# A change to a kernel

A Trainium2 kernel in raw Bass. Each change is traced through the code before it is run; then its result is given, and at the end why.

## The inputs

From the reference program:

~~~python
D_MODEL = 1024
BATCH = 1
SEQ = 256
DEPTH = 2
N_HEADS = 16
HEAD_DIM = D_MODEL // N_HEADS
N_KV_GROUPS = 4
HEADS_PER_GROUP = N_HEADS // N_KV_GROUPS
N_BRANCH = 3
CMP_LEN = 32
CMP_STRIDE = 16
CMP_HIDDEN = 4 * HEAD_DIM
SLC_LEN = 64
SLC_TOP_N = 16
WINDOW = 512
Q_BLOCK = 64
D_FF = 2816
CONV_WIDTH = 3
RMS_EPS = 1e-6
NEG_INF = -1e30
FORCE_SCORE = 1e30
GRID_W = 64
CTX_LEN = 256
N_MIXERS = 3
Q_BLOCK_2 = 128
ROPE_BASE = 10000.0
NORM_EPS = 1e-6
DIFF_DH = 64
DIFF_HEADS = D_MODEL // (2 * DIFF_DH)
GQA_DH = 128
GQA_HEADS = D_MODEL // GQA_DH
GQA_KV_HEADS = max(GQA_HEADS // 4, 1)
GQA_GROUP = GQA_HEADS // GQA_KV_HEADS
GLA_HEADS = 4
GLA_DK = D_MODEL // 2
GLA_DV = D_MODEL
GLA_DK_H = GLA_DK // GLA_HEADS
GLA_DV_H = GLA_DV // GLA_HEADS
GLA_GATE_RANK = 16
GLA_TAU = 16.0
GLA_CHUNK = 64
FFN_HIDDEN = ((8 * D_MODEL // 3 + 255) // 256) * 256
N_A = len(range(0, DEPTH, N_MIXERS))
N_B = len(range(1, DEPTH, N_MIXERS))
N_C = len(range(2, DEPTH, N_MIXERS))
def setup_inputs(seed=0):
    out = dict(first_inputs(seed))
    for name, value in second_inputs(seed + 1).items():
        if name != "x":
            out[name + "_2"] = value
    return out
def setup_inputs(seed=0):
    import zlib
    import numpy as np
    out = dict(_drawn_inputs(seed))
    spreads = {}
    factors = {'ada_b': 2.814,
     'kv_norm_g': 3.07,
     'kv_ada_b': 8.0,
     'cmp_pos': 3.199,
     'ada_b_2': 5.0,
     'norm1_g_2': 8.0,
     'norm2_g_2': 8.0,
     'diff_q_norm_2': 8.0,
     'diff_k_norm_2': 8.0,
     'diff_lambda_q1_2': 64.0,
     'diff_lambda_k1_2': 64.0,
     'diff_lambda_q2_2': 8.0,
     'diff_lambda_k2_2': 8.0,
     'diff_subln_2': 8.0,
     'gqa_q_norm_2': 8.0,
     'gqa_k_norm_2': 8.0}
    for name, (base, spread) in spreads.items():
        noise = np.random.default_rng([zlib.crc32(name.encode()), seed]).standard_normal(out[name].shape)
        drawn = base * np.exp(spread * noise) if base else spread * noise
        out[name] = jnp.asarray(drawn.astype(out[name].dtype))
    for name, factor in factors.items():
        out[name] = (out[name] * factor).astype(out[name].dtype)
    return out
~~~

## The kernel

This version passes the check below. Parts that the changes do not touch are left out, as marked.

~~~python
from contextlib import ExitStack, contextmanager
import concourse.bass as bass
import numpy as np
from concourse import mybir
F32 = mybir.dt.float32
F32R = mybir.dt.float32r
ALU = mybir.AluOpType
ACT = mybir.ActivationFunctionType
AX_X = mybir.AxisListType.X
P = 128
D = 1024
KC = D // P
SEQ = 256
FF = 2816
FC = FF // P
UNIT = 2048
WCOL = UNIT // KC
RING = 3
ADA_RING = 2
EPS = 1e-6
DH = 64
HEADS = 16
GROUPS = 4
R = HEADS // GROUPS
CMP_LEN, CMP_STRIDE = 32, 16
N_CMP = (SEQ - CMP_LEN) // CMP_STRIDE + 1
NB = GROUPS * N_CMP
MASKED = -1e30
GELU_SCALE = (2.0 / np.pi) ** 0.5
# ... lines 30 to 32 left out
VEC_UNITS = 4
FIRST = 2 * VEC_UNITS
CMP_AT = 14
# ... lines 36 to 41 left out
    def done(self, ins, sem, label=None, by=1):
        ins.then_inc(sem, by)
        self.now[sem.name] = self.now.get(sem.name, 0) + by
        if label is not None:
            assert label not in self.marks, label
            self.marks[label] = self.now[sem.name]
    def at(self, label):
        return 1 if self.known is None else self.known[label]
def trace(nc, t, io, out, stop):
    ctx = ExitStack()
    with ctx:
        def sb(name, shape, dt=F32):
            return ctx.enter_context(nc.sbuf_tensor(name, shape, dt))
        def sem(name):
            return ctx.enter_context(nc.semaphore(name))
# ... lines 57 to 59 left out
        ada = sb("ada", [P, ADA_RING, UNIT])
# ... lines 61 to 63 left out
        mid = sb("mid", [P, FC * 512])
        silu_t = sb("silu_t", [P, 2, 512])
        gate_b = sb("gate_b", [P, 2, D])
        diag = sb("diag", [P, 2, 512])
        ident = sb("ident", [P, P])
        ones = sb("ones", [P, P])
        cols = sb("cols", [P, 512])
        modv = sb("modv", [P, 32, 16])
        modc = sb("modc", [P, 3, 16])
        ada_row = sb("ada_row", [P, 512])
# ... lines 74 to 78 left out
        astat = sb("astat", [P, 2, 8, 4])
        bank_all = ctx.enter_context(nc.psum_tensor("bank", [P, 8, 512], F32))
        bank = [bank_all[:, i, :] for i in range(8)]
        norm_s = sb("norm_s", [P, 8, 8])
        q_scale = sb("q_scale", [P, KC])
        w_landed = [sem(f"w_landed{i}") for i in range(RING)]
        ada_landed = [sem(f"ada_landed{i}") for i in range(ADA_RING)]
        hi_done = sem("hi_done")
# ... lines 87 to 92 stand in the diff
        ada_col = sem("ada_col")
        acc_s = sem("acc_s")
        part_done = [sem(f"part_done{i}") for i in range(3)]
        silu_done = sem("silu_done")
        mid_done = sem("mid_done")
        mhi_done = sem("mhi_done")
        mlo_done = sem("mlo_done")
        rows_landed = sem("rows_landed")
        x_landed = sem("x_landed")
        late_landed = sem("late_landed")
        tables_landed = sem("tables_landed")
        lam_landed = sem("lam_landed")
        pe_s = sem("pe_s")
        dve_s = sem("dve_s")
        act_s = sem("act_s")
        pool_s = sem("pool_s")
        stored = sem("stored")
        class Sub:
            pass
        col_at = {}
# ... lines 113 to 133 left out
        def rv(v):
            return v if v < CMP_AT else v + 1
# ... lines 136 to 139 left out
        def ring_free(n):
            m = n // VEC_UNITS
            v = m if m < CMP_AT else m - 1
            if m != CMP_AT and v in made_by_dve(m + 1):
                return acc_s, 8 * len(made_by_dve(m)) + 2 * (n % VEC_UNITS) + 2
            return ada_used, n + 1 - VEC_UNITS * len(made_by_dve(m))
# ... lines 146 to 171 left out
        def add(kind, w_in, w_out, T, nvec, v0, g_pre, g_post, weight, steps, parts, bsteps, Td=None):
# ... lines 173 to 186 left out
        subs = []
# ... lines 188 to 199 left out
        subs = subs[:stop]
        def x_mark(si, tt):
            prev = si - 1
# ... lines 203 to 232 left out
        for J in range(len(nsa_jobs) + 7):
            if 0 <= J - 2 < len(nsa_jobs):
                nsa_slots += [("t", J - 2, kt) for kt in range((nsa_jobs[J - 2][3] + P - 1) // P)]
            if J >= 6 and (J - 6) % 3 == 2:
# ... lines 237 to 242 stand in the diff
            return 2.0 ** (-8.0 * (g * R + r + 1) / HEADS)
        flat_gate = gate_b[:, :, :].rearrange("p c d -> p (c d)")
        flat_diag = diag[:, :, :].rearrange("p h d -> p (h d)")
        flat_ada = ada[:, :, :].rearrange("p s n -> p (s n)")
# ... lines 247 to 250 left out
        flat_astat = astat[:, :, :, :].rearrange("p b k r -> p (b k r)")
        class Wide:
# ... lines 253 to 277 left out
            def tables(w, n):
                k = 0 if n < 4 else 1
                return (flat_gate[:, k * 1024:k * 1024 + 512], flat_gate[:, k * 1024 + 512:k * 1024 + 1024],
                        flat_diag[:, 512 + k * 256:768 + k * 256])
# ... lines 282 to 287 stand in the diff
        lam_in = mid[:, 10240:10496].rearrange("p (k d) -> p k d", k=4)
        acc = gate_b[:, 1, :]
        NEG_LAM = stat[:, 30:31]
# ... lines 291 to 330 left out
        def lo_mark(s, k, c=None):
            if s["T"] == 256:
                return (f"s{s['n']}", "lo", group_of(s, k, 1), 1)
            return (f"s{s['n']}", "lo", k, 1 if c is None else c)
# ... lines 335 to 345 left out
        at = [KEEP]
# ... lines 347 to 353 left out
        kcT = keep(NB)
        vc = keep(GROUPS * DH)
        dist = keep(2, 256).rearrange("p (t s) -> p t s", t=2)
        dist_c = keep(2, N_CMP).rearrange("p (t s) -> p t s", t=2)
# ... lines 358 to 367 stand in the diff
                  silu_t[:, :, :].rearrange("p h d -> p (h d)"))]
        o_sum = [mid[:, o:o + 256] for o in (5120, 5376)]
        o_add = [mid[:, o:o + 256] for o in (9700, 9956)]
# ... lines 371 to 379 left out
        def _(sp):
            def load_unit(u, src, k, i=None, per=0, n=None):
                s = u % RING
                if u >= RING or i is not None:
                    sp.wait_ge(lo_done, u - RING + 1 + (0 if i is None else i * per))
                dst = stage[:, s, 0:k * (n or UNIT // k)].rearrange("p (k n) -> p k n", k=k)
                sp.dma_start(dst, src).then_inc(w_landed[s], 16)
            def load_vec(v, src, j, half, i=None):
                for q in (2 * half, 2 * half + 1):
                    n = rv(v) * VEC_UNITS + q
                    s = n % ADA_RING
                    if v == subs[7]["v"] and i is None:
                        sp.wait_ge(pe_s, t.at(("ada", "free")))
# ... lines 393 to 400 left out
                    sp.dma_start(ada[:, s, :].rearrange("p (k n) -> p k n", k=2), a).then_inc(ada_landed[s], 16)
# ... lines 402 to 406 left out
            for at, rows, flat in pieces:
                done = 0
                while done < rows:
# ... lines 410 to 412 left out
                    sp.dma_start(diag[r:r + k, 0, c:c + P], flat[done:done + k, :]).then_inc(rows_landed, 16)
# ... lines 414 to 416 left out
            sp.dma_start(xs[:, 0:2, :], io["x"][0].rearrange("(t p) d -> p t d", p=P)).then_inc(x_landed, 16)
            for n in range(FIRST):
                src, j = ada_src(n // VEC_UNITS)
                q = n % VEC_UNITS
                a = src[q * 2 * P:(q + 1) * 2 * P, j * D:(j + 1) * D].rearrange("(k p) n -> p k n", p=P)
                sp.dma_start(ada_first[n].rearrange("p (k n) -> p k n", k=2), a).then_inc(first_landed[n], 16)
            for k in range(RING):
# ... lines 424 to 436 stand in the diff
                sp.wait_ge(pe_s, t.at((f"s{prev['n']}", "gate", prev["Td"] // 256 - 1, 1)))
                for k in range(2):
                    sp.dma_start(flat_diag[:, k * 256:k * 256 + 2 * w.dh].rearrange("p (t d) -> p t d", t=2),
                                 w.rope[k].rearrange("(t p) d -> p t d", p=P)).then_inc(tables_landed, 16)
                for k in range(2):
                    src = io[w.norms[k]][0].partition_broadcast(P).unsqueeze(1).broadcast_to([P, w.hh, w.dh])
                    sp.dma_start(flat_diag[:, 512 + k * 256:768 + k * 256].rearrange("p (h d) -> p h d", d=w.dh),
                                 src).then_inc(tables_landed, 16)
                if w.diff:
                    for k, name in enumerate(("q1", "k1", "q2", "k2")):
                        sp.dma_start(lam_in[:, k, :], io[f"diff_lambda_{name}_2"][0].partition_broadcast(P)).then_inc(lam_landed, 16)
# ... lines 448 to 456 left out
            for s in subs:
                u = s["u"]
                if s["kind"] == "ffn":
                    first = ada_src(s["v"])
                    later = ada_src(s["v"] + 1) if s["nvec"] > 1 else (None, 0)
                    def block3(k0, i):
                        for k in range(3):
                            c0 = k * WCOL if i is None else i * (3 * WCOL) + k * WCOL
                            c1 = FF + k * WCOL if i is None else i * (3 * WCOL) + (FF + k * WCOL)
                            if i is not None or u + 2 * k >= RING:
# ... lines 467 to 474 stand in the diff
                    for_steps(sp, s, block3)
                    for k in (9, 10):
                        load_unit(u + 2 * k, col_unit(s["w_in"], k * WCOL), KC)
# ... lines 478 to 481 left out
                elif s["kind"] == "conv":
                    sp.dma_start(w2[:, :, :], io["cmp_w2"].rearrange("k (h p) d -> p (k h) d", p=P)).then_inc(late_landed, 16)
                    sp.dma_start(xs[:, 2:4, :], io["ctx_2"][0].rearrange("(t p) d -> p t d", p=P)).then_inc(late_landed, 16)
# ... lines 485 to 492 left out
                elif s["kind"] in ("kv", "nsa", "diff", "gqa"):
                    if s["kind"] in ("diff", "gqa"):
                        load_tables(s)
                    for k in range(s["units"]):
                        if s["kind"] == "nsa" and k == 4:
# ... lines 498 to 507 stand in the diff
                            for half in range(2):
                                load_vec(s["v"] + k, *ada_src(s["v"] + k), half)
            for tt in range(2):
                sp.wait_ge(dve_s, t.at(x_mark(len(subs), tt)))
                sp.dma_start(out[0, tt * P:(tt + 1) * P, :], xs[:, tt, :]).then_inc(stored, 16)
            sp.wait_ge(stored, 32)
        @block.gpsimd
        def _(pool):
# ... lines 516 to 554 left out
            def lo_pair(s, k, c):
# ... lines 556 to 558 left out
                dst = h_at(h_lo, s, k, 2 * c, 2).rearrange("p (t c) -> p t c", t=2)
# ... lines 560 to 568 left out
                    t.done(g.tensor_tensor(o_sum[k % 2], o_sum[k % 2], o_add[c % 2], ALU.add), pool_s, (tag, "add", c))
# ... lines 570 to 582 left out
        def _(act):
# ... lines 584 to 717 left out
            def table(func):
# ... lines 719 to 722 left out
                else:
                    act.wait_ge(pool_s, t.at("ident"))
                t.done(a.activation(stat[:, 26:27], ident[:, 0:1], func), act_s, ("table", n))
            def gate(s, tag, c):
                for h in range(2):
                    act.wait_ge(pe_s, t.at((tag, "gate", c, h)))
                    t.done(a.copy(gate_b[:, c, h * 512:(h + 1) * 512], gate_bank(s, h)[:, :]), act_s, (tag, "gateb", c, h))
            def kv_act(s, tag):
                u = s["u"]
                for n in range(6):
# ... lines 733 to 736 left out
                    if n in (2, 4):
                        for q in range(2):
                            act.wait_ge(*unit_part(s, tag, n, q))
                            for src in range(2):
                                for dst in range(2):
                                    ins = a.copy(kT[64 * dst:64 * dst + 64, n // 2 - 1, 2 * q + src, :],
                                                 bank[2 * (n % 2) + q][64 * src:64 * src + 64, 0:256])
                            t.done(ins, act_s, (tag, "ev", n, q))
# ... lines 745 to 756 stand in the diff
                for n in range(4):
                    split(u + n + AHEAD)
                    for q in range(2):
                        act.wait_ge(*unit_part(s, tag, n, q))
                        t.done(a.activation(qT[:, 2 * n + q, :], bank[2 * (n % 2) + q][:, 0:256], ACT.Copy,
                                            scale=q_scale[:, 2 * n + q:2 * n + q + 1]), act_s, (tag, "ev", n, q))
# ... lines 763 to 766 left out
                for J in range(len(jobs) + 3):
                    if J < len(jobs):
                        g, tt, br, nk = jobs[J]
                        pr = probs[J % 4]
                        act.wait_ge(dve_s, t.at((tag, "bias", J)))
                        if br == 0:
                            ins = a.activation(pr[:, :, 0:nk], pr[:, :, 0:nk], ACT.Exp, scale=-1.0)
                        else:
                            for r in range(R):
                                ins = a.activation(pr[:, r, 0:nk], pr[:, r, 0:nk], ACT.Exp, scale=-1.0,
                                                   bias=n_stat(J, 0)[:, r:r + 1], accum_out=n_stat(J, 1)[:, r:r + 1])
# ... lines 778 to 790 left out
            def wide_act(s, tag):
# ... lines 792 to 795 left out
                for n in range(s["units"] + 1):
                    if n < s["units"]:
# ... lines 798 to 800 left out
                        for half in halves:
                            act.wait_ge(*unit_part(s, tag, n, half == halves[-1]))
                            b = w.out_bank(n, half)[:, :]
                            if n < w.nk:
                                if 2 <= n:
                                    act.wait_ge(pe_s, t.at((tag, "ut", n - 2)))
                                dst = w.nat(n)[:, half * 512:(half + 1) * 512]
                            else:
                                c0 = (n - w.nk) * WCOL
                                dst = w.v[:, 2 * half:2 * half + 2, c0:c0 + WCOL]
                                b = b.rearrange("p (k c) -> p k c", k=2)
                            t.done(a.copy(dst, b), act_s, (tag, "ev", n, half))
                        if n < w.nk:
                            if n:
                                act.wait_ge(dve_s, t.at((tag, "rsum", n - 1)))
                            act.wait_ge(act_s, t.at((tag, "ev", n, halves[-1])))
# ... lines 817 to 821 left out
                    if 0 <= i < w.nk:
                        act.wait_ge(pe_s, t.at((tag, "ut", i)))
                        for c in range(2):
                            k = w.tiles(i) * P
                            if w.diff and i == 0 and c == 0:
                                act.wait_ge(*ring_free(rv(s["v"] - 1) * VEC_UNITS + 3))
# ... lines 828 to 833 left out
            def diff_act(s, tag, w):
                jobs = diff_jobs
                for J in range(len(jobs) + 3):
                    if J < len(jobs):
# ... lines 838 to 848 stand in the diff
                        nk = (4 - jobs[i][2]) * P
                        act.wait_ge(pe_s, t.at((tag, "jt", i)))
                        t.done(a.copy(aT_d[i % 2][:, 0:nk], bank[4 + i % 2][:, 0:nk]), act_s, (tag, "evT", i))
                    if 0 <= J - 3 and jobs[J - 3][1] == 3:
                        h = jobs[J - 3][0]
                        act.wait_ge(pe_s, t.at((tag, "pv", J - 3)))
                        t.done(a.copy(w.qT[:, h, :], bank[6 + h % 2][:, :]), act_s, (tag, "evO", h))
                        act.wait_ge(act_s, t.at((tag, "evO", h)))
                        if h >= 2:
# ... lines 858 to 864 stand in the diff
                    t.done(a.activation(mid[:, h * 512:(h + 1) * 512], bank[h % 4][:, :], ACT.Copy, scale=SUBLN), act_s, (tag, "evo", h))
                    if h == 3:
                        mid_split(s, 0)
                t.marks[(tag, "o")] = t.now["act_s"]
                gate(s, tag, 1)
            def gqa_act(s, tag, w):
                jobs = gqa_jobs
                for J in range(len(jobs) + 3):
                    if J < len(jobs):
                        b = J % 2
                        act.wait_ge(dve_s, t.at((tag, "neg", J)))
                        if J >= 2:
                            act.wait_ge(pe_s, t.at((tag, "jt", J - 2)))
                        t.done(a.activation(probs_g[b], bank[b][:, :], ACT.Exp, bias=astat[:, b, 1, 0:1],
                                            accum_out=astat[:, b, 2, 0:1]), act_s, (tag, "exp", J))
                    if 0 <= J - 2 < len(jobs):
                        i = J - 2
                        act.wait_ge(pe_s, t.at((tag, "jt", i)))
# ... lines 883 to 890 left out
            act.wait_ge(dve_s, t.at("cols"))
# ... lines 892 to 896 left out
            for si, s in enumerate(subs):
# ... lines 898 to 904 left out
                if s["kind"] == "ffn":
                    def step(j, i=None):
# ... lines 907 to 909 left out
                        for q in range(2):
# ... lines 911 to 913 left out
                                act.wait_ge(w_used, u + 2 * j + 1 + ci)
                            if c + 2 * j + q >= 2 or i is not None:
# ... lines 916 to 921 stand in the diff
                        mid_split(s, 0)
                    step(10)
                elif s["kind"] == "conv":
# ... lines 925 to 954 left out
        def _(dve):
# ... lines 956 to 1126 left out
            def gate(s, tag, st):
                if st == 0:
                    dve.wait_ge(ada_col, rv(mv(s, 2)) + 1)
# ... lines 1130 to 1135 left out
                for h in range(2):
                    if st:
                        dve.wait_ge(pe_s, t.at((tag, "gate", st - 1, h)))
# ... lines 1139 to 1141 left out
            def kv_dve(s, tag):
                u = s["u"]
                for n in range(6):
# ... lines 1145 to 1148 left out
                    if n < 2:
                        for q in range(2):
                            dve.wait_ge(*unit_part(s, tag, n, q))
                            for src in range(2):
                                b = bank[2 * (n % 2) + q][64 * src:64 * src + 64, 0:256]
# ... lines 1154 to 1178 stand in the diff
                    split(u + n + AHEAD)
                dve.wait_ge(pool_s, t.at(("distances", 1)))
                dve.wait_ge(act_s, t.at((tag, "gexp")))
# ... lines 1182 to 1189 left out
                for J in range(len(jobs) + 8):
                    if 0 <= J - 4 < len(jobs):
# ... lines 1192 to 1197 left out
                        if br == 1:
                            dst = o_sum[k % 2]
                            if k >= 2:
                                dve.wait_ge(pe_s, t.at((tag, "slot", nsa_slot["f", k - 2, 0])))
                        else:
                            dst = o_add[c % 2]
# ... lines 1204 to 1224 left out
                            t.done(v.tensor_tensor(pr[:, :, 0:nk], pr[:, :, 0:nk], least, ALU.subtract), dve_s, (tag, "bias", J))
# ... lines 1226 to 1238 left out
                        t.done(v.tensor_tensor(n_stat(i, 4), n_stat(i, 3), gate_, ALU.mult), dve_s, (tag, "coef", i))
# ... lines 1240 to 1324 left out
            def diff_dve(s, tag, w):
                jobs = diff_jobs
                def osum(h):
                    dve.wait_ge(act_s, t.at((tag, "osq", h)))
                    t.done(v.reduce_sum(ada_row[:, 4 * h:4 * h + 4], silu_t[:, h % 2, :].rearrange("p (t d) -> p t d", t=4), AX_X), dve_s, (tag, "osum", h))
                for J in range(len(jobs) + 1):
                    if J < len(jobs):
# ... lines 1332 to 1359 stand in the diff
                for h in range(8):
                    o = w.qT[:, h, :].rearrange("p (t d) -> p t d", t=4)
                    rs = ada_row[:, 96 + 4 * h:100 + 4 * h].unsqueeze(2).broadcast_to([P, 4, P])
                    t.done(v.tensor_tensor(o, o, rs, ALU.mult), dve_s, (tag, "on", h))
                gate(s, tag, 1)
            def gqa_dve(s, tag, w):
                jobs = gqa_jobs
                for J in range(len(jobs) + 1):
# ... lines 1368 to 1372 left out
                        t.done(v.tensor_scalar(astat[:, b, 1, 0:1], astat[:, b, 0, 0:1], -1.0, None, ALU.mult), dve_s, (tag, "neg", J))
                    if 0 <= J - 1:
# ... lines 1375 to 1378 left out
                        dve.wait_ge(dve_s, t.at((tag, "inv", i)))
# ... lines 1380 to 1387 left out
            t.done(v.tensor_copy(cols[:, 0:ncol], bank[0][:, 0:ncol]), dve_s, "cols")
# ... lines 1389 to 1393 left out
            for si, s in enumerate(subs):
# ... lines 1395 to 1404 left out
                if s["kind"] == "ffn":
                    def step(j, i=None):
# ... lines 1407 to 1410 left out
                        for q in range(2):
# ... lines 1412 to 1416 left out
                                dve.wait_ge(w_used, u + 2 * j + 2 + k)
                            o = (2 * j + q) * T if i is None else i * (6 * T) + (2 * j + q) * T
                            v.tensor_tensor(mid[:, bass.ds(o, T)], silu_t[:, q, 0:T], bank[2 + q][:, 0:T], ALU.mult).then_inc(mid_done, 1)
# ... lines 1420 to 1430 stand in the diff
                            vec_col(s["v"], i)
                    for_steps(dve, s, block3)
# ... lines 1433 to 1442 left out
                elif s["kind"] == "conv":
                    w0 = col_at["a_conv"]
                    for j in range(4):
# ... lines 1446 to 1454 left out
                        for q in range(2):
                            n = c + 2 * j + q
                            k = 2 * j + q
                            cs, vp = silu_t[:, q, 0:256], conv_t[:, q, 0:258]
# ... lines 1459 to 1517 left out
        def _(pe):
# ... lines 1519 to 1663 left out
            def rows_product(s, tag, dst, slot, tt, width, first):
# ... lines 1665 to 1667 left out
                for k in ks:
                    if first:
                        if lo_second(s, k, 0):
                            pe.wait_ge(dve_s, t.at((f"s{s['n']}", "lo", 4, 0)))
                        pe.wait_ge(pool_s, t.at(lo_mark(s, k, tt // 2 if T == 512 else None)))
# ... lines 1673 to 1678 left out
            def kv_pe(s, tag):
                u, T = s["u"], s["T"]
                for n in range(6):
                    pe.wait_ge(lo_done, u + n + 1)
                    if n == 1:
                        pe.wait_ge(ada_col, rv(subs[s["n"] - 1]["v"] + 4) + 1)
                    for q in range(2):
                        if n >= 2 and not (n in (3, 5) and q):
                            eng, who = (dve_s, n - 2) if n < 4 else (act_s, n - 2)
                            if (n - 2) % 2 == 0 or n - 2 == 1 or q == 0:
                                pe.wait_ge(eng, t.at((tag, "ev", who, q)))
# ... lines 1690 to 1693 left out
                        else:
                            ins = cols_product(s, bank[2 * (n % 2) + q], (u + n) % RING, q, n == 0 and q == 0)
                            if q:
# ... lines 1697 to 1717 stand in the diff
                        m.matmul(bank[6 + half][64 * half:64 * half + 64, 0:NB], w2[:, hc, :], gT[:, hc, 0:NB],
# ... lines 1719 to 1728 stand in the diff
                    pe.wait_ge(lo_done, u + n + 1)
                    for q in range(2):
                        if n >= 2:
                            pe.wait_ge(act_s, t.at((tag, "ev", n - 2, q)))
# ... lines 1733 to 1738 left out
                pe.wait_ge(act_s, t.at((tag, "ev", 2, 0)))
# ... lines 1740 to 1742 left out
                pe.wait_ge(act_s, t.at((tag, "ev", 3, 1)))
# ... lines 1744 to 1802 left out
            def wide_pe(s, tag):
# ... lines 1804 to 1834 left out
                for k in (n - 1, n):
                    pe.wait_ge(act_s, t.at((tag, "ev", k, 1)))
                pe.wait_ge(act_s, t.at((tag, "evu", w.nk - 1)))
                jobs = diff_jobs if w.diff else gqa_jobs
                for J in range(len(jobs) + 3):
# ... lines 1840 to 1849 left out
                        else:
                            ins = m.matmul(bank[b][:, :], w.qT[:, h, tt * P:(tt + 1) * P], w.kT[:, h // 4, :], start=True, stop=True)
                        t.done(ins, pe_s, (tag, "s", J))
# ... lines 1853 to 1859 stand in the diff
                        for kt in range(4 - k0):
                            ins = m.transpose(dst[:, kt * P:(kt + 1) * P], src[:, kt * P:(kt + 1) * P], ident[:, :])
                        t.done(ins, pe_s, (tag, "jt", i))
# ... lines 1863 to 1907 left out
            for si, s in enumerate(subs):
# ... lines 1909 to 1931 left out
                if s["kind"] == "ffn":
                    def block3(j0, i):
                        for j in range(3):
                            first = i is None and j == 0
# ... lines 1936 to 1942 stand in the diff
                            up_step(j, i, 2, (0, 2), first, also)
                        if has_vec(s, i) and not s["dv"]:
                            vec_sum(s["v"], i)
                    for_steps(pe, s, block3)
                    also = {}
# ... lines 1948 to 1954 left out
                elif s["kind"] == "conv":
                    v0, v1 = s["v"], s["v"] + 1
                    def early_gate():
                        pe.wait_ge(ada_col, rv(v1) + 1)
# ... lines 1959 to 1988 left out
NAMES = ["x", "c", "ada_w", "ada_b", "norm_g", "ffn_w_in", "ffn_w_out", "a_w_in", "a_conv", "a_w_out", "kv_norm_g",
# ... lines 1990 to 1997 left out
    inv = np.float32(10000.0) ** (-np.arange(0, half, 2, dtype=np.float32) / np.float32(half))
# ... lines 1999 to 2002 left out
    io = {n: nc.dram_tensor(f"in_{n}", shapes[n], F32, kind="ExternalInput").ap() for n in NAMES + ["rope64", "rope128"]}
# ... lines 2004 to 2017 left out
~~~

## The check

Each version is built for the chip and then run in the instruction-level simulator with its race detector on. The run must end, and the outputs must be finite and agree with the reference within bounds. A version can fail by a data race, a semaphore race, a deadlock, NaN or inf, wrong values, a read of memory that it has not written, or a refusal by the build. The simulator fills memory that was never written with NaN and refuses most reads of bytes that still belong to an earlier tile. The race detector takes semaphore waits and drains, with what follows from them, as order. Queue order serves between TensorE's matmuls and transposes, except in the row-tile case below; on another engine it does not order a compute instruction's write after an earlier compute instruction's read, whatever the distance. It also counts as data races, when nothing orders them, two engines on one PSUM bank and 32-partition quadrant, reads included; two matmuls from different row tiles of one tiling mode into one bank and quadrant; and two Pool instructions in which different Q7 cores both read or both write the same 16 partitions, the cores being counted from each operand's start partition. A wait on an engine's compute instruction covers its earlier compute instructions. Most reads of SBUF or PSUM bytes last written under another tensor's name are refused, padding included.

## Change 1, to the kernel above

~~~diff
--- before.py
+++ after.py
@@ -87,6 +87,7 @@
         lo_done = sem("lo_done")
         w_used = sem("w_used")
         first_landed = [sem(f"first_landed{n}") for n in range(FIRST)]
+        cmp_landed = sem("cmp_landed")
         ada_used = sem("ada_used")
         ada_rowed = sem("ada_rowed")
         ada_sum = sem("ada_sum")
@@ -237,6 +238,8 @@
                 nsa_slots.append(("f", (J - 6) // 3, 0))
         nsa_slot = {x: n for n, x in enumerate(nsa_slots)}
         nsa_vec = {2 + 2 * n: (n // 2, n % 2) for n in range(12)}
+        def after_kv(s):
+            return s["n"] > 0 and subs[s["n"] - 1]["kind"] == "kv"
         def last_slot(i):
             return nsa_slot["t", i, (nsa_jobs[i][3] + P - 1) // P - 1]
         def slope(g, r):
@@ -282,6 +285,15 @@
         diff_jobs = [(h, tt, 0 if tt < 2 else 2) for h in range(8) for tt in range(4)]
         gqa_jobs = [(h, tt, 0) for h in range(8) for tt in range(2)]
         probs_d = [[mid[:, 8192 + b * D + m_ * 512:8192 + b * D + (m_ + 1) * 512] for m_ in range(2)] for b in range(2)]
+        probs_d += [[gate_b[:, b, m_ * 512:(m_ + 1) * 512] for m_ in range(2)] for b in range(2)]
+        def d_max(J, m_=slice(0, 2)):
+            return flat_astat[:, J % 4 * 8:J % 4 * 8 + 2][:, m_]
+        def d_coef(J):
+            return flat_astat[:, J % 4 * 8 + 2:J % 4 * 8 + 3]
+        def d_inv(J):
+            return flat_astat[:, J % 4 * 8 + 3:J % 4 * 8 + 4]
+        def d_den(J, m_):
+            return ada_row[:, 128 + 2 * J + m_:129 + 2 * J + m_]
         aT_d = [mid[:, 10240 + b * 512:10240 + (b + 1) * 512] for b in range(2)]
         probs_g = [mid[:, 6144 + b * 512:6144 + (b + 1) * 512] for b in range(2)]
         pT_g = [mid[:, 7168 + b * 512:7168 + (b + 1) * 512] for b in range(2)]
@@ -358,10 +370,20 @@
         seen_c = keep(2, N_CMP).rearrange("p (t s) -> p t s", t=2)
         kc2 = mid[:, 0:2 * GROUPS * 272].rearrange("p (k g t) -> p k g t", k=2, g=GROUPS)
         blk = mid[:, 2176:2176 + 2 * 16 * NB].rearrange("p (k c n) -> p k c n", k=2, c=16)
-        hx = silu_t[:, 0, 0:4 * NB].rearrange("p (h n) -> p h n", h=2)
-        hx2 = silu_t[:, 0, 256:256 + 4 * NB].rearrange("p (h n) -> p h n", h=2)
-        hx3 = silu_t[:, 1, 0:4 * NB].rearrange("p (h n) -> p h n", h=2)
-        gT = silu_t[:, 1, 256:256 + 4 * NB].rearrange("p (h n) -> p h n", h=2)
+        hx, hx2, hx3, hg = (flat_diag[:, k * 256:(k + 1) * 256] for k in range(4))
+        gT = hx2.rearrange("p (h n) -> p h n", h=2)
+        def blk_in(kv, c):
+            o = 2176 + (kv * 16 + c) * NB
+            return mid[:, o:o + 64]
+        def cmp_places(q, kv):
+            if q == 0:
+                return [(ada[:, kv, :], slice(0, 8), ada_landed[kv])]
+            if kv == 0:
+                return [(flat_gate, slice(0, 8), ada_landed[0])]
+            return [(silu_t[:, :, :].rearrange("p h d -> p (h d)"), slice(0, 4), cmp_landed), (flat_diag, slice(4, 8), ada_landed[1])]
+        def cmp_weight(q, kv, c):
+            dst, cs, _ = [x for x in cmp_places(q, kv) if x[1].start <= c < x[1].stop][0]
+            return dst[:, (c - cs.start) * 256:(c - cs.start + 1) * 256]
         qT = mid[:, 2048:4096].rearrange("p (c t) -> p c t", c=KC)
         probs = [a.rearrange("p (r s) -> p r s", r=R) for a in
                  (gate_b[:, 0, :], gate_b[:, 1, :], diag[:, :, :].rearrange("p h d -> p (h d)"),
@@ -424,13 +446,17 @@
                 if k == 2:
                     sp.wait_ge(ada_used, 4)
                 load_unit(k, subs[0]["w_in"][:, k % 2 * FF + k // 2 * WCOL:k % 2 * FF + (k // 2 + 1) * WCOL].rearrange("(k p) n -> p k n", p=P), KC)
-            def load_cmp(kv):
+            def load_cmp(prev, s):
+                for n in (CMP_AT * VEC_UNITS, CMP_AT * VEC_UNITS + 1):
+                    sp.wait_ge(*ring_free(n - ADA_RING))
+                sp.wait_ge(dve_s, t.at((f"s{prev['n']}", "x", 1, 1)))
+                sp.wait_ge(pe_s, t.at((f"s{prev['n']}", "gate", 0, 1)))
+                sp.wait_ge(act_s, t.at((f"s{s['n']}", "xss", 1, 1)))
                 for q in range(2):
-                    n = CMP_AT * VEC_UNITS + 2 * kv + q
-                    sp.wait_ge(*ring_free(n - ADA_RING))
-                    src = io["cmp_w1"][kv][q * D:(q + 1) * D, :].rearrange("(c p) h -> p c h", p=P)
-                    sp.dma_start(ada[:, n % ADA_RING, :].rearrange("p (c h) -> p c h", c=KC), src).then_inc(ada_landed[n % ADA_RING], 16)
-            cmp_late = []
+                    for kv in range(2):
+                        for dst, c, sem_ in cmp_places(q, kv):
+                            src = io["cmp_w1"][kv][q * D + c.start * P:q * D + c.stop * P, :].rearrange("(c p) h -> p c h", p=P)
+                            sp.dma_start(dst.rearrange("p (c h) -> p c h", h=256), src).then_inc(sem_, 16)
             def load_tables(s):
                 w = Wide(s)
                 prev = subs[s["n"] - 1]
@@ -467,8 +493,6 @@
                                 load_unit(u + 2 * k, col_unit(s["w_in"], c0), KC, i, 6)
                             if i is not None or u + 2 * k + 1 >= RING:
                                 load_unit(u + 2 * k + 1, col_unit(s["w_in"], c1), KC, i, 6)
-                            if i is None and cmp_late:
-                                load_cmp(cmp_late.pop())
                             if k != (1 if s["dv"] else 2) and has_vec(s, i):
                                 src, j0 = first if i is None else (later[0], later[1] - 1)
                                 load_vec(s["v"], src, j0, min(k, 1), i)
@@ -498,10 +522,9 @@
                             load_unit(u + k, s["w_in"][:, D:D + 48].rearrange("(k p) n -> p k n", p=P), KC, n=48)
                         else:
                             load_unit(u + k, col_unit(s["w_in"], k * WCOL), KC)
-                    if s["kind"] == "kv":
-                        load_cmp(0)
-                        cmp_late.append(1)
-                    else:
+                        if s["kind"] == "kv" and k == 2:
+                            load_cmp(subs[s["n"] - 1], s)
+                    if s["kind"] != "kv":
                         b_units(s, u + s["units"])
                     if s["kind"] == "nsa":
                         for k in range(s["nvec"]):
@@ -745,12 +768,18 @@
                     elif n in (3, 5):
                         act.wait_ge(w_used, u + n + 1)
                         t.done(a.copy(vn[:, n // 2 - 1, :, :], bank[2 * (n % 2)][:, :].rearrange("p (k c) -> p k c", k=2)), act_s, (tag, "ev", n, 0))
-                act.wait_ge(dve_s, t.at((tag, "gin")))
-                t.done(a.activation(hx2, hx3, ACT.Tanh, scale=GELU_SCALE), act_s, (tag, "tanh"))
-                act.wait_ge(pe_s, t.at((tag, "kc")))
-                a.mul(kcT[0:64, :], bank[6][0:64, 0:NB], 0.5)
-                a.mul(kcT[64:128, :], bank[7][64:128, 0:NB], 0.5)
-                t.done(a.mul(vc[0:N_CMP, :], bank[5][0:N_CMP, 0:GROUPS * DH], 0.5), act_s, (tag, "kept"))
+            def cmp_act(j):
+                if j == 0:
+                    act.wait_ge(dve_s, t.at("cmp_gin"))
+                    t.done(a.activation(hx2, hx3, ACT.Tanh, scale=GELU_SCALE), act_s, "cmp_tanh")
+                elif j == 1:
+                    act.wait_ge(pe_s, t.at("cmp_turned"))
+                    t.done(a.copy(gT, bank[5][:, 0:256].rearrange("p (h n) -> p h n", h=2)), act_s, "cmp_gT")
+                else:
+                    act.wait_ge(pe_s, t.at("cmp_out"))
+                    a.mul(kcT[0:64, :], bank[6][0:64, 0:NB], 0.5)
+                    a.mul(kcT[64:128, :], bank[7][64:128, 0:NB], 0.5)
+                    t.done(a.mul(vc[0:N_CMP, :], bank[4][0:N_CMP, 0:GROUPS * DH], 0.5), act_s, "cmp_kept")
             def nsa_act(s, tag):
                 u = s["u"]
                 act.wait_ge(dve_s, t.at("q_scale"))
@@ -838,11 +867,11 @@
                         h, tt, k0 = jobs[J]
                         b, nk = J % 2, (4 - k0) * P
                         act.wait_ge(dve_s, t.at((tag, "neg", J)))
-                        if J >= 2:
-                            act.wait_ge(pe_s, t.at((tag, "jt", J - 2)))
+                        if J >= 4:
+                            act.wait_ge(pe_s, t.at((tag, "jt", J - 4)))
                         for m_ in range(2):
-                            ins = a.activation(probs_d[b][m_][:, 0:nk], bank[2 * b + m_][:, 0:nk], ACT.Exp,
-                                               bias=astat[:, b, 1, m_:m_ + 1], accum_out=astat[:, b, 2, m_:m_ + 1])
+                            ins = a.activation(probs_d[J % 4][m_][:, 0:nk], bank[2 * b + m_][:, 0:nk], ACT.Exp,
+                                               bias=d_max(J, slice(m_, m_ + 1)), accum_out=d_den(J, m_))
                         t.done(ins, act_s, (tag, "exp", J))
                     if 0 <= J - 2 < len(jobs):
                         i = J - 2
@@ -858,7 +887,7 @@
                             act.wait_ge(dve_s, t.at((tag, "osum", h - 2)))
                         t.done(a.activation(silu_t[:, h % 2, :], w.qT[:, h, :], ACT.Square), act_s, (tag, "osq", h))
                 act.wait_ge(dve_s, t.at((tag, "omean")))
-                t.done(a.activation(ada_row[:, 64:96], ada_row[:, 32:64], ACT.Sqrt), act_s, (tag, "oroot"))
+                t.done(a.activation(ada_row[:, 64:96], ada_row[:, 32:64], ACT.Sqrt, scale=1.0 / P), act_s, (tag, "oroot"))
                 gate(s, tag, 0)
                 for h in range(8):
                     act.wait_ge(pe_s, t.at((tag, "ot", h)))
@@ -916,6 +945,8 @@
                                 act.wait_ge(mid_done, c + 2 * j + q - 1 + ci)
                             a.activation(silu_t[:, q, 0:T], bank[q][:, 0:T], ACT.Silu).then_inc(silu_done, 1)
                         split(u + 2 * j + 3, i, per)
+                        if after_kv(s) and i is None and j < 3:
+                            cmp_act(j)
                     for_steps(act, s, lambda j0, i: [step(j, i) for j in range(3)])
                     step(9)
                     if T == 256:
@@ -1154,25 +1185,27 @@
                                 v.tensor_copy(kc2[0:64, n, 2 * q + src, 0:256], b)
                                 ins = v.tensor_copy(kc2[64:128, n, 2 * q + src, 0:255], b[:, 1:256])
                             t.done(ins, dve_s, (tag, "ev", n, q))
-                for kv in range(2):
-                    for c in range(16):
+                    if n in (3, 4):
+                        kv = n - 3
                         dve.wait_ge(dve_s, t.at((tag, "ev", kv, 1)))
-                        src = kc2[:, kv, :, 2 * c:2 * c + CMP_STRIDE * (N_CMP - 1) + 1:CMP_STRIDE]
-                        col = col_at["cmp_pos"] + kv * 16 + c
-                        ins = v.tensor_scalar(blk[:, kv, c, :].rearrange("p (g n) -> p g n", g=GROUPS), src,
-                                              cols[:, col:col + 1], None, ALU.add)
-                    t.done(ins, dve_s, (tag, "blk", kv))
+                        for c in range(16):
+                            src = kc2[:, kv, :, 2 * c:2 * c + CMP_STRIDE * (N_CMP - 1) + 1:CMP_STRIDE]
+                            col = col_at["cmp_pos"] + kv * 16 + c
+                            ins = v.tensor_scalar(blk[:, kv, c, :].rearrange("p (g n) -> p g n", g=GROUPS), src,
+                                                  cols[:, col:col + 1], None, ALU.add)
+                        t.done(ins, dve_s, (tag, "blk", kv))
+            def cmp_gelu():
                 dve.wait_ge(ada_sum, CMP_AT + 1)
-                v.tensor_copy(hx[:, 0, :], bank[4][:, 0:2 * NB])
-                v.tensor_copy(hx[:, 1, :], bank[5][:, 0:2 * NB]).then_inc(ada_rowed, 1)
+                v.tensor_copy(hx, bank[4][:, 0:256]).then_inc(ada_rowed, 1)
                 dve.wait_ge(ada_rowed, rowed(CMP_AT))
-                t.done(v.tensor_tensor(hx2, hx, hx, ALU.mult), dve_s, (tag, "sq"))
-                dve.wait_ge(dve_s, t.at((tag, "sq")))
-                t.done(v.tensor_scalar(hx3, hx2, 0.044715, 1.0, ALU.mult, ALU.add), dve_s, (tag, "poly"))
-                dve.wait_ge(dve_s, t.at((tag, "poly")))
-                t.done(v.tensor_tensor(hx3, hx3, hx, ALU.mult), dve_s, (tag, "gin"))
-                dve.wait_ge(act_s, t.at((tag, "tanh")))
-                v.scalar_tensor_tensor(out=gT, in0=hx2, scalar=1.0, in1=hx, op0=ALU.add, op1=ALU.mult).then_inc(ada_col, 1)
+                t.done(v.tensor_tensor(hx2, hx, hx, ALU.mult), dve_s, "cmp_sq")
+                dve.wait_ge(dve_s, t.at("cmp_sq"))
+                t.done(v.tensor_scalar(hx3, hx2, 0.044715, 1.0, ALU.mult, ALU.add), dve_s, "cmp_poly")
+                dve.wait_ge(dve_s, t.at("cmp_poly"))
+                t.done(v.tensor_tensor(hx3, hx3, hx, ALU.mult), dve_s, "cmp_gin")
+            def cmp_gelu_end():
+                dve.wait_ge(act_s, t.at("cmp_tanh"))
+                v.scalar_tensor_tensor(out=hg, in0=hx2, scalar=1.0, in1=hx, op0=ALU.add, op1=ALU.mult).then_inc(ada_col, 1)
             def nsa_dve(s, tag):
                 u = s["u"]
                 for n in range(5):
@@ -1332,28 +1365,28 @@
                         h, tt, k0 = jobs[J]
                         b, nk = J % 2, (4 - k0) * P
                         dve.wait_ge(pe_s, t.at((tag, "s", J)))
-                        for m_ in range(2):
-                            ins = v.reduce_max(astat[:, b, 0, m_:m_ + 1], bank[2 * b + m_][:, 0:nk], AX_X)
-                        t.done(ins, dve_s, (tag, "max", J))
-                        dve.wait_ge(dve_s, t.at((tag, "max", J)))
-                        t.done(v.tensor_scalar(astat[:, b, 1, 0:2], astat[:, b, 0, 0:2], -1.0, None, ALU.mult), dve_s, (tag, "neg", J))
+                        if J >= 4:
+                            dve.wait_ge(dve_s, t.at((tag, "p", J - 4)))
+                        t.done(v.reduce_max(d_max(J), bank_all[:, 2 * b:2 * b + 2, 0:nk], AX_X, negate=True), dve_s, (tag, "neg", J))
                     if 0 <= J - 1:
                         i = J - 1
-                        b, nk = i % 2, (4 - jobs[i][2]) * P
-                        p0, p1 = probs_d[b][0][:, 0:nk], probs_d[b][1][:, 0:nk]
+                        nk = (4 - jobs[i][2]) * P
+                        p0, p1 = probs_d[i % 4][0][:, 0:nk], probs_d[i % 4][1][:, 0:nk]
                         dve.wait_ge(act_s, t.at((tag, "exp", i)))
-                        t.done(v.reciprocal(astat[:, b, 3, 0:2], astat[:, b, 2, 0:2]), dve_s, (tag, "inv", i))
+                        t.done(v.reciprocal(d_inv(i), d_den(i, 1)), dve_s, (tag, "inv", i))
                         dve.wait_ge(dve_s, t.at((tag, "inv", i)))
-                        t.done(v.tensor_scalar(astat[:, b, 4, 0:1], astat[:, b, 3, 1:2], NEG_LAM, None, ALU.mult), dve_s, (tag, "coef", i))
-                        t.done(v.tensor_scalar(p0, p0, astat[:, b, 3, 0:1], None, ALU.mult), dve_s, (tag, "p0", i))
-                        dve.wait_ge(dve_s, t.at((tag, "p0", i)))
-                        t.done(v.scalar_tensor_tensor(out=p0, in0=p1, scalar=astat[:, b, 4, 0:1], in1=p0, op0=ALU.mult, op1=ALU.add), dve_s, (tag, "p", i))
+                        t.done(v.scalar_tensor_tensor(out=d_coef(i), in0=d_inv(i), scalar=NEG_LAM, in1=d_den(i, 0), op0=ALU.mult, op1=ALU.mult), dve_s, (tag, "coef", i))
+                        dve.wait_ge(dve_s, t.at((tag, "coef", i)))
+                        t.done(v.scalar_tensor_tensor(out=p0, in0=p1, scalar=d_coef(i), in1=p0, op0=ALU.mult, op1=ALU.add), dve_s, (tag, "p", i))
                     if J >= 8 and J % 4 == 0:
                         osum((J - 8) // 4)
                 gate(s, tag, 0)
+                d0 = ada_row[:, 128:192].rearrange("p (j m) -> p j m", m=2)[:, :, 0]
+                t.done(v.tensor_tensor(ada_row[:, 32:64], d0, d0, ALU.mult), dve_s, (tag, "d2"))
                 osum(7)
                 dve.wait_ge(dve_s, t.at((tag, "osum", 7)))
-                t.done(v.tensor_scalar(ada_row[:, 32:64], ada_row[:, 0:32], 1.0 / P, EPS, ALU.mult, ALU.add), dve_s, (tag, "omean"))
+                dve.wait_ge(dve_s, t.at((tag, "d2")))
+                t.done(v.scalar_tensor_tensor(out=ada_row[:, 32:64], in0=ada_row[:, 32:64], scalar=EPS * P, in1=ada_row[:, 0:32], op0=ALU.mult, op1=ALU.add), dve_s, (tag, "omean"))
                 dve.wait_ge(act_s, t.at((tag, "oroot")))
                 t.done(v.reciprocal(ada_row[:, 96:128], ada_row[:, 64:96]), dve_s, (tag, "oinv"))
                 dve.wait_ge(dve_s, t.at((tag, "oinv")))
@@ -1420,11 +1453,15 @@
                     def block3(j0, i):
                         for j in range(3):
                             step(j, i)
+                            if after_kv(s) and i is None and j == 0:
+                                cmp_gelu()
                             if s["dv"]:
                                 if j == 0 and i is not None:
                                     acc_col(s["v"], 5, i)
                                 if j < 2:
                                     acc_ops(s["v"], range(4 * j, 4 * j + 4), i)
+                                if after_kv(s) and i is None and j == 0:
+                                    cmp_gelu_end()
                             elif j == 1 and has_vec(s, i):
                                 vec_row(s["v"], i)
                         if has_vec(s, i) and not s["dv"]:
@@ -1697,21 +1734,29 @@
                                 ins.then_inc(w_used, 1)
                             else:
                                 t.done(ins, pe_s, (tag, "pu", n))
-                for q in range(VEC_UNITS):
-                    n = CMP_AT * VEC_UNITS + q
-                    kv = q // 2
+                cmp_first(tag)
+                pe.wait_ge(act_s, t.at((tag, "ev", 4, 1)))
+            def cmp_first(tag):
+                for n in range((CMP_AT + 1) * VEC_UNITS - ADA_RING, (CMP_AT + 1) * VEC_UNITS):
                     pe.wait_ge(ada_landed[n % ADA_RING], landed(n))
-                    pe.wait_ge(dve_s, t.at((tag, "blk", kv)))
-                    if q == 0 and s["n"] + 1 < len(subs):
-                        pe.wait_ge(pool_s, t.at(lo_mark(subs[s["n"] + 1], KC - 1)))
+                pe.wait_ge(cmp_landed, 16)
+                pe.wait_ge(dve_s, t.at((tag, "blk", 1)))
+                pe.wait_ge(pool_s, t.at(lo_mark(subs[4], KC - 1)))
+                for q in range(2):
                     for c in range(KC):
-                        for hc in range(2):
-                            ins = m.matmul(bank[4 + hc][:, kv * NB:(kv + 1) * NB],
-                                           ada[:, n % ADA_RING, c * 256 + hc * P:c * 256 + (hc + 1) * P],
-                                           blk[:, kv, q % 2 * KC + c, :], start=(q % 2 == 0 and c == 0), stop=(q % 2 == 1 and c == KC - 1))
-                    ins.then_inc(ada_used, 1)
+                        for kv in range(2):
+                            ins = m.matmul(bank[4][64 * kv:64 * kv + 64, 0:256], blk_in(kv, q * KC + c), cmp_weight(q, kv, c),
+                                           start=(q == 0 and c == 0), stop=(q == 1 and c == KC - 1), tile_position=(0, 64 * kv))
+                            if c == KC - 1:
+                                ins.then_inc(ada_used, 1)
                 m.matmul(bank[6][0:64, 0:64], ones[:, 0:64], ones[:, 0:64], start=True, stop=True).then_inc(ada_sum, 1)
+            def cmp_turn():
                 pe.wait_ge(ada_col, CMP_AT + 1)
+                for hc in range(2):
+                    ins = m.transpose(bank[5][:, hc * P:(hc + 1) * P], hg[:, hc * P:(hc + 1) * P], ident[:, :])
+                t.done(ins, pe_s, "cmp_turned")
+            def cmp_second():
+                pe.wait_ge(act_s, t.at("cmp_gT"))
                 pe.wait_ge(late_landed, 32)
                 for half in range(2):
                     for hc in range(2):
@@ -1719,10 +1764,9 @@
                                  start=(hc == 0), stop=(hc == 1), tile_position=(0, 64 * half))
                 for g in range(GROUPS):
                     for hc in range(2):
-                        ins = m.matmul(bank[5][0:N_CMP, g * DH:(g + 1) * DH], gT[:, hc, NB + g * N_CMP:NB + (g + 1) * N_CMP],
+                        ins = m.matmul(bank[4][0:N_CMP, g * DH:(g + 1) * DH], gT[:, hc, 64 + g * N_CMP:64 + (g + 1) * N_CMP],
                                        w2[:, 2 + hc, :], start=(hc == 0), stop=(hc == 1))
-                t.done(ins, pe_s, (tag, "kc"))
-                pe.wait_ge(act_s, t.at((tag, "kept")))
+                t.done(ins, pe_s, "cmp_out")
             def nsa_pe(s, tag):
                 u, T = s["u"], s["T"]
                 for n in range(4):
@@ -1853,7 +1897,7 @@
                     if 0 <= J - 2 < len(jobs):
                         i = J - 2
                         h, tt, k0 = jobs[i]
-                        src, dst = (probs_d[i % 2][0], bank[4 + i % 2]) if w.diff else (probs_g[i % 2], bank[2 + i % 2])
+                        src, dst = (probs_d[i % 4][0], bank[4 + i % 2]) if w.diff else (probs_g[i % 2], bank[2 + i % 2])
                         pe.wait_ge(dve_s, t.at((tag, "p", i)))
                         if i >= 2:
                             pe.wait_ge(act_s, t.at((tag, "evT", i - 2)))
@@ -1936,7 +1980,11 @@
                             if j < 2 and has_vec(s, i) and not first and not s["dv"]:
                                 vec_acc(s["v"], j, i)
                             also = None
-                            if s["dv"] and j == 0 and i is not None:
+                            if after_kv(s) and i is None:
+                                kv_tag = f"s{s['n'] - 1}"
+                                also = ({(0, 1): (lambda: pe.wait_ge(act_s, t.at((kv_tag, "ev", 5, 0))),)},
+                                        {(1, 1): (cmp_turn,)}, {(1, 0): (cmp_second,)})[j]
+                            elif s["dv"] and j == 0 and i is not None:
                                 also = {(0, 1): (lambda: acc_sum(s["v"], 5, i),)}
                             elif first and s["nvec"] and not fills(s) and not s["dv"]:
                                 also = {(0, 0): (lambda: vec_acc(s["v"], 0),)}
~~~

### Trace

1. Inventory, in diff order.
- New semaphore `cmp_landed`; new helper `after_kv`.
- `probs_d` grows to four pairs, the new ones in `gate_b`. `d_max/d_coef/d_inv` use `flat_astat` columns 0..31; `d_den` uses `ada_row` 128..191.
- `hx,hx2,hx3,hg` move to `flat_diag`; `blk_in` is 64 wide. Compression weights go to `ada` slots 0/1, `flat_gate`, `silu_t` and `flat_diag`.
- SP: `load_cmp` runs once, after kv unit 2; the `cmp_late` path is removed.
- ACT: `cmp_act(j)` moves into the next FFN's first three steps; the diff exps use four buffers; `oroot` gets `scale=1.0/P`.
- DVE: `blk` is built at n=3,4; GELU moves to FFN step 0; diff statistics are reworked.
- PE: `cmp_first`, `cmp_turn`, `cmp_second`; banks 4, 5, 6, 7.

2. Load sizes. N_CMP=15, NB=60. `ada[:, kv, :]` has 2048 columns = 8·256. `flat_gate` has 2·1024. `silu_t` has 1024 = 4·256, `flat_diag` 1024 = 4·256, indexed by `(c - cs.start)`. All fit.

3. Semaphore counts. `ada_landed[0]` gets q0kv0 and q1kv0; `ada_landed[1]` gets q0kv1 and the diag piece: two each, as units 56..59 gave before. Could two DMAs in flight on one semaphore pass a wait early? `cmp_first` waits only for `landed(58)` and `landed(59)`, the full totals, plus `cmp_landed, 16`. The Trainium skill's DMA page warns about partial counts; no partial total is awaited here. `ada_used` rises at `c == KC - 1` for two q and two kv: four, as before. `ring_free(58)` and `ring_free(59)` ask for the third and fourth, later than both `ada` slots' last reads (q=0).

4. Are the borrowed destinations free when SP writes? `gate_b` is read by the x update: `("x",1,1)` of prev is awaited. `diag` is read by PE for the gate: `("gate",0,1)` is awaited. `silu_t` as FFN scratch is covered by x, and the square scratch by `("xss",1,1)` of kv. Whether the next FFN's norm uses `silu_t` or `diag` lies in omitted lines; nothing printed shows it. `acc` is `gate_b[:,1,:]`: FFN step 0 runs `cmp_gelu`, whose `ada_sum` wait covers the PE reads, before `acc_ops`. FFN step 0's own `silu_t` writes follow a PE product queued behind `cmp_first`.

5. `blk_in` reads 64 columns where 60 belong. For kv=0 c=15 the last four are kv=1 c=0, and PE waits for `("blk",1)`. For kv=1 c=15: o=4036, end 4100, while `blk` ends at 4096. Columns 4096..4099 of `mid` were written under the same name by an earlier FFN (22·256=5632 columns), so they are finite. They feed only output rows 124..127. Those rows become `gT` columns 124..127; the consumers use 0..59 and 64..123. Finite leftovers do no harm.

6. Matmul legality. Stationary [128,64], moving [128,256], output `bank[4][64*kv:64*kv+64, 0:256]`, position (0,64·kv). The two open groups share bank 4, each with its own start. The Trainium skill's PSUM page makes the clear per bank × written quadrant: quadrants 0-1 against 2-3, so neither clears the other. There is one row tile, so queue order holds.

7. Layout: rows 64·kv+n hold the hidden vector. Two transposes give [hidden, 128 rows] at `hc*P`; `gT` is h=2, n=128. Keys are `0:NB`, values `64 + g*15`. Correct.

8. GELU hazards. `cmp_sq` to `cmp_poly` to `cmp_gin` is chained by waits. ACT overwrites `hx2` after `cmp_gin`, which follows the poly read. DVE reads `hx2` after `cmp_tanh`. ACT rewrites it as `gT` after `cmp_turned`, behind `ada_col`, behind the DVE read. PE reads `gT` after `cmp_gT`. The copy out of bank 4 precedes `cmp_second`'s writes there by the same chain.

9. The removed `kept` wait. Which PSUM hazards did it close? Banks 0/1: `("ev",4,1)` now. Bank 2: `("ev",5,0)` at (0,1), before the up-half products if key 0 is the gate half, as `silu_t` from `bank[q]` suggests. Bank 3: last read at `("ev",1,1)`, before `blk` 1. ACT's late reads of banks 4, 6, 7 at `cmp_act(2)`: could PE overwrite them? The next visible extra is `acc_sum(s["v"], 5, i)` in the following block, and its 5 reads as a bank number. Bank 5's last ACT read is `cmp_gT`, awaited by `cmp_second`. Down products need ACT's `mid_split`, issued after `cmp_act(2)`. The helper bodies are omitted.

10. Deadlock? ACT: step 0, tanh (needs DVE step 0 and gelu), step 1, including `split(u+5)`, then `cmp_turned`. PE reaches (1,1) of j=1 with units u+2 and u+3, the latter split in ACT step 0. DVE's `cmp_gelu_end` follows `acc_ops(0..3)`, needing `load_vec` half 0, which SP issues at k=0 after `ring_free(58/59)`, met by `cmp_first`. PE j=2 (1,0) needs `cmp_gT` and units whose splits precede it. No cycle. `cmp_gelu_end` sits under `s["dv"]`; the printed lines do not state that flag for this FFN, though this diff's placement relies on it.

11. SP at kv k==2 waits only for the previous sub's completion, kv's xss and older ring entries. None depends on kv unit 3.

12. Diff attention buffers. ACT J writes pair J%4 after `jt` J-4, which waits for `p` J-4, so the second map's DVE read is covered. First trips J=2,3 write `gate_b`: the rope tables there are consumed before the transposes that `evu` and then PE scores depend on. Last trips: `jt` 31 is awaited in `evT` before `gate` copies to `gate_b[:,0]`.

13. Statistics. Column group J%4·8: DVE rewrites `d_max` after `("p", J-4)`, which followed exp J-4, covering ACT's bias read. At i=J-1 the same wait came one trip earlier, so `d_inv` and `d_coef` are safe. `coef` waits for `inv`; `p` waits for `coef`. `reduce_max` over [P,2,nk] to [P,2] spans two banks, both covered by `("s",J)`; `negate=True` yields the bias sign. The Trainium skill does not describe negate.

14. Algebra. p = p0 − λ·(den0/den1)·p1 = den0 × the old value. Squares scale by den0². `omean` = den0²·EPS·128 + sum; Sqrt with scale 1/128 gives sqrt(mean + EPS·den0²) = den0·old root. Division cancels den0. Column 4h+tt of the sums matches J=4h+tt in `d0`. `d2` is awaited before `omean`. `ada_row` 128..191 is disjoint from 0..127.

15. Weighing. No printed line gives a race, a cycle or a wrong value. The riskiest access is the DMA of compression weights into `gate_b`/`silu_t`/`diag` beside live scratch, closed by the x, gate and xss waits; next is bank 4 and 6/7 reuse without `kept`. Residual risk is in omitted norm and accumulation bodies. The forecast is a pass.

Verdict before the run: it passes the check (chance of passing: 77 in 100).

### Result

The version failed with a data race.

~~~text
RaceCondition: Single-core race (core 0)
WRITE(gate_b) without proper synchronization with prior op READ(gate_b) which is PE instruction #3531, but this WRITE is only synchronized with PE instructions through #3530. The current op is SDMA packets on HWDGE queue of SP (qSPDynamicHW) engines 0,1,2,3,4,5,6,7,8,9,10,11,12,13,14,15 (#161 on engine 0).
Prior Instruction I-12091 :  PE Matmult wait:S[ada_col]>=13 out=[dt.float32@bank_set+1024:[[4096, 128], [1, 4]]] in=[dt.float32@ones_set:[[128, 128], [1, 4]], dt.float32@gate_b_set+1024:[[2048, 128], [1, 128]]] start_tensor_calc=True stop_tensor_calc=True tile_size=(128, 128) tile_position=(0, 0) 
Current Instruction I-453 :  SP DMACopy out=[dt.float32@gate_b_set:[[2048, 128], [256, 8], [1, 256]]] in=[dt.float32@in_cmp_w1_set+262144:[[256, 128], [32768, 8], [1, 256]]] queue=qSPDynamicHW mode=Copy oob_is_err=True cce_op=AluOpType.bypass single_packet=False ant_dge_precooked=True  update:S[ada_landed0]+=16
~~~

## Trying a fix

The message names the SP queue's DMA of `cmp_w1` rows 1024 on, which writes all of `gate_b`: the `q == 1`, `kv == 0` piece of `load_cmp`. It is ordered after PE instructions through #3530. PE #3531 waits for `ada_col` 13 and multiplies `gate_b` elements 1024 to 1151, the start of `acc = gate_b[:, 1, :]`, into bank 2. That is likely the sum of vector 13. `("gate", 0, 1)` is an earlier PE result, and the x and `xss` waits follow the residual stream, not this sum. Change 1's new destination `flat_gate` set off the race. The load must also wait until that sum is done. `kv_pe` holds its n == 1 product for the previous sub's fifth vector, apparently this one, before unit 3, so `ada_col` at `CMP_AT` comes in time and covers every product behind the column. One wait ahead of all pieces mends it.

~~~diff
--- before.py
+++ after.py
@@ -453,4 +453,5 @@
                 sp.wait_ge(pe_s, t.at((f"s{prev['n']}", "gate", 0, 1)))
                 sp.wait_ge(act_s, t.at((f"s{s['n']}", "xss", 1, 1)))
+                sp.wait_ge(ada_col, CMP_AT)
                 for q in range(2):
                     for kv in range(2):
~~~

The column of vector 13 is taken after all its PE sums, so `ada_col` at 14 orders the DMA behind every read of `acc`. The count excludes the compression, whose increment is the fifteenth, so the wait does not depend on the load itself. A deadlock would need the sum to sit behind kv unit 3, which the n == 1 wait speaks against. The larger risk is a hidden second race on `silu_t` or `diag` in the omitted norm code. Chance of passing: 77 in 100.

The patched version passed the check.

The run confirms that `ada_col` at `CMP_AT` covers the sum and brings no deadlock; the patched version was not run on a chip. It cures the fault and keeps the early load. That #3531 belongs to vector 13, and that its column follows the whole sum, was guessed from left-out bodies. The wait also takes in DVE's column step after PE's reads, which the fault does not need; a wait on `ada_sum`, at the sum itself, may be a narrower place.

## Why change 1 failed

The deciding rule comes from the check: only semaphore waits and drains, with what follows from them, order a DMA's write after a PE read. The ring waits in `load_cmp` concern `ada` slots; where `ring_free` returns `acc_s` they show DVE's adds, not PE's later read. Before the change `load_cmp` wrote only `ada`, so `acc` was never its target.

A chip is exposed too: the Trainium skill's architecture overview says that the engines run in parallel and synchronize only through semaphores. How often the sum would come out wrong was not measured.

The trace in hindsight. Step 4 went wrong. It says "`gate_b` is read by the x update: `("x",1,1)` of prev is awaited", then considers `acc` only in the following FFN. PE's read of `acc` for the vector summed before the compression was never listed.

Three printed places pointed to it: the alias `acc = gate_b[:, 1, :]`; `ring_free`, which can return `acc_s`, a count other than PE's sum; and `kv_pe`, which at n == 1 still waits on `ada_col` for `subs[s["n"] - 1]["v"] + 4`, so vector work of the previous sub reaches into kv.

Step 3 evaluated `ring_free(58)` and `ring_free(59)`, which guard the loads after the compression weights; the waits inside `load_cmp`, on 54 and 55, were never evaluated. Step 11's phrase "the previous sub's completion" says too much, since the x and gate marks do not cover the vector sum; its conclusion, that no wait depends on kv unit 3, is not touched by the failure. Step 15 repeated that closure for `gate_b`. Its residual risk, omitted norm and accumulation bodies, touched the right area but named no access. The patched version passed, so no second fault showed.

To carry over. When a DMA gains a borrowed destination, list every alias of that buffer and its last reader and writer on each engine, then match each of them to a wait or to what follows from one. A mark for the producer's adds or for an earlier PE result does not cover a later PE sum of the same bytes.
